# A change to a kernel

A Trainium2 kernel in raw Bass. Each change is traced through the code before it is run; then its result is given, and at the end why.

## The inputs

From the reference program:

~~~python
D_MODEL = 1024
BATCH = 1
SEQ = 1024
DEPTH = 1
CHUNK = 64
HEAD_DIM = 64
SB_HEADS = D_MODEL // 4 // HEAD_DIM
SB_WIDTH = SB_HEADS * HEAD_DIM
SB_BLOCK = 128
LRU_WIDTH = D_MODEL // 2
LRU_BLOCKS = 8
LRU_BLOCK_DIM = LRU_WIDTH // LRU_BLOCKS
LRU_C = 8.0
CONV_WIDTH = 4
SWA_HEADS = D_MODEL // 4 // HEAD_DIM
SWA_KV_HEADS = 2
SWA_GROUP = SWA_HEADS // SWA_KV_HEADS
SWA_WIDTH = SWA_HEADS * HEAD_DIM
SWA_KV_WIDTH = SWA_KV_HEADS * HEAD_DIM
WINDOW = 128
WINDOW_CHUNKS = WINDOW // CHUNK
REL_BUCKETS = 32
REL_MAX_DIST = 128
D_MIX = SB_WIDTH + LRU_WIDTH + SWA_WIDTH
D_IN = 3 * SB_WIDTH + 2 * LRU_WIDTH + SWA_WIDTH + 2 * SWA_KV_WIDTH
D_FF = 4 * D_MODEL
EPS = 1e-6
NEG_INF = -1e30
kernel_name = "hymba_style_sb_rglru_swa_encoder"
_drawn_inputs = setup_inputs
def setup_inputs(seed: int = 0) -> dict:
    key = jax.random.key(seed)
    ks = jax.random.split(key, 20)
    f32 = jnp.float32
    L = DEPTH
    def nrm(k, shape, scale):
        return jax.random.normal(k, shape, f32) * scale
    def gain(k, shape):
        return 1.0 + 0.05 * jax.random.normal(k, shape, f32)
    a0 = jax.random.uniform(ks[10], (L, LRU_WIDTH), f32, 0.9, 0.999)
    return {
        "x": jax.random.normal(ks[0], (BATCH, SEQ, D_MODEL), f32),
        "g_pre_mix": gain(ks[1], (L, D_MODEL)),
        "w_in": nrm(ks[2], (L, D_MODEL, D_IN), D_MODEL ** -0.5),
        "conv_w": nrm(ks[3], (L, CONV_WIDTH, LRU_WIDTH), CONV_WIDTH ** -0.5),
        "conv_b": nrm(ks[4], (L, LRU_WIDTH), 0.01),
        "lru_wa": nrm(ks[5], (L, LRU_BLOCKS, LRU_BLOCK_DIM, LRU_BLOCK_DIM), LRU_BLOCK_DIM ** -0.5),
        "lru_ba": nrm(ks[6], (L, LRU_WIDTH), 0.01),
        "lru_wx": nrm(ks[7], (L, LRU_BLOCKS, LRU_BLOCK_DIM, LRU_BLOCK_DIM), LRU_BLOCK_DIM ** -0.5),
        "lru_bx": nrm(ks[8], (L, LRU_WIDTH), 0.01),
        "lru_lambda": jnp.log(a0) - jnp.log1p(-a0),
        "swa_sinks": nrm(ks[9], (L, SWA_HEADS), 0.5),
        "rel_bias": nrm(ks[11], (REL_BUCKETS, SWA_HEADS), 0.5),
        "g_group": gain(ks[12], (L, D_MIX)),
        "w_out": nrm(ks[13], (L, D_MIX, D_MODEL), D_MIX ** -0.5),
        "g_post_mix": gain(ks[14], (L, D_MODEL)),
        "g_pre_mlp": gain(ks[15], (L, D_MODEL)),
        "w_ff_in": nrm(ks[16], (L, D_MODEL, D_FF), D_MODEL ** -0.5),
        "w_ff_out": nrm(ks[17], (L, D_FF, D_MODEL), D_FF ** -0.5),
        "g_post_mlp": gain(ks[18], (L, D_MODEL)),
    }
def setup_inputs(seed=0):
    import zlib
    import numpy as np
    out = dict(_drawn_inputs(seed))
    spreads = {}
    factors = {'lru_ba': 41.591, 'lru_bx': 29.392, 'swa_sinks': 200.0}
    for name, (base, spread) in spreads.items():
        noise = np.random.default_rng([zlib.crc32(name.encode()), seed]).standard_normal(out[name].shape)
        drawn = base * np.exp(spread * noise) if base else spread * noise
        out[name] = __import__('jax').numpy.asarray(drawn.astype(out[name].dtype))
    for name, factor in factors.items():
        out[name] = (out[name] * factor).astype(out[name].dtype)
    return out
~~~

## The kernel

This version passes the check below. Parts that the changes do not touch are left out, as marked.

~~~python
import math
from contextlib import ExitStack
import numpy as np
import concourse.bass as bass
from concourse import mybir
F32 = mybir.dt.float32
F32R = mybir.dt.float32r
U32 = mybir.dt.uint32
ALU = mybir.AluOpType
ACT = mybir.ActivationFunctionType
AX_X = mybir.AxisListType.X
P = 128
BANK = 512
S = 1024
D = 1024
HEAD = 64
CHUNK = 64
DFF = 4 * D
LRU_TILES = 4
EPS = 1e-6
NEG_INF = -1e30
SIGN = 0x80000000
LRU_C = 8.0
CONV_WIDTH = 4
# ... lines 25 to 27 left out
TOK = S // P
KD = D // P
HALVES = S // BANK
GRANULE = 256
IN_COLS = [768, 1024, 1280, 1536, 0, 256, 1792, 2048, 512]
N_IN = len(IN_COLS)
# ... lines 34 to 36 left out
CHUNK_FF = 1024
STAGES = 2 * DFF // CHUNK_FF
PRODUCTS = 7
P1, P2, P6, P5, P7, P3, P4 = range(PRODUCTS)
FRESH = (P1, P2, P5, P4)
A_SLOTS, B_SLOTS = 3, 4
COLUMNS = {"g_pre_mix": KD, "g_pre_mlp": KD, "g_group": KD, "conv_w": CONV_WIDTH * LRU_TILES,
           "conv_b": LRU_TILES, "lru_ba": LRU_TILES, "lru_bx": LRU_TILES, "lru_lambda": LRU_TILES}
# ... lines 45 to 54 left out
def encoder_layer(nc, x, w_in, lru_wa, lru_wx, swa_sinks, rel_bias, w_out, g_post_mix, w_ff_in,
# ... lines 56 to 58 left out
    with ExitStack() as ctx:
        K = 1024
        base = (nc.sbuf_base + 31) // 32 * 32
        ACT_AT, W_AT, STAGE_AT, Y_AT, X_AT, WORK_AT, CONST_AT = (
# ... lines 63 to 67 left out
        def const(name, width):
            t = at(name, [P, width], cursor[0])
            cursor[0] += (4 * width + 31) // 32 * 32
            return t
        def sem(name):
            return ctx.enter_context(nc.semaphore(name))
# ... lines 74 to 103 left out
        stage = at("stage", [P, 2, 1024], STAGE_AT)
# ... lines 105 to 114 left out
                      at("out_gained3", [P, 2, D], ACT_AT + 32 * K))
        work = at("work", [P, 6, S], WORK_AT)
# ... lines 117 to 123 stand in the diff
            columns_c[:, at:at + width] for at, width in zip(first, COLUMNS.values()))
        norm_x, eps_row = conv_w_c[:, 0:TOK], conv_w_c[:, TOK:2 * TOK]
# ... lines 126 to 132 stand in the diff
        sumsq_b = const("sumsq_b", TOK)
        var_b = const("var_b", TOK)
        var = const("var", 3 * TOK)
        ln_var = const("ln_var", 3 * TOK)
        rs0 = const("rs0", 3 * TOK)
        rs_t = const("rs_t", 3 * TOK)
        rstd = const("rstd", 3 * TOK)
# ... lines 140 to 147 left out
        rel_slide = work[0:CHUNK, 2, 0:4 * P].rearrange("p (h k) -> p h k", h=4)
        ps = ctx.enter_context(nc.psum_tensor("ps", [P, 8, BANK], F32))
        wt_slots = (work[:, 4, :], work[:, 5, :], rs_row)
        win_p = (work[:, 1, :], work[:, 3, :], sb_w[:, 2, :], sb_w[:, 3, :])
        win_bank = (4, 6, 0, 2)
        x_loaded = [sem(f"x_loaded{i}") for i in range(4)]
        xt_loaded = [sem(f"xt_loaded{i}") for i in range(len(XT_PARTS))]
# ... lines 155 to 160 stand in the diff
        tables_ready, flip_ready = sem("tables_ready"), sem("flip_ready")
        ident_ready = sem("ident_ready")
# ... lines 163 to 165 left out
        band_ready, band_copied = sem("band_ready"), sem("band_copied")
# ... lines 167 to 173 left out
        proj_ready, proj_copied = sem("proj_ready"), sem("proj_copied")
# ... lines 175 to 181 left out
        win_scores, win_max, win_exp, win_probs = (
            sem("win_scores"), sem("win_max"), sem("win_exp"), sem("win_probs"))
        turned_ready, turned_copied = sem("turned_ready"), sem("turned_copied")
        win_out, win_copied = sem("win_out"), sem("win_copied")
# ... lines 186 to 191 left out
        grp_sq, grp_sum, grp_var, grp_rs0, mix_hi, mix_lo = (
            sem("grp_sq"), sem("grp_sum"), sem("grp_var"), sem("grp_rs0"),
# ... lines 194 to 216 left out
        def proj_tile(g, n):
            if g < 4:
                return xr[:, 2 * g + n, :]
            if g == C_KV:
                return xr[:, 8 + n, :]
            return y[:, 2 * min(g - 4, 2) + n, :]
# ... lines 223 to 229 stand in the diff
        def w_slot(t, slot, kind):
            v = t[:, slot, :]
# ... lines 232 to 273 left out
        def slot_free(eng, g):
            if 2 <= g < N_IN + 2:
                eng.wait_ge(proj_ready, 4 * (g - 1))
            elif g >= N_IN + 2:
                eng.wait_ge(y_ready, banks_out(g - 1 - N_IN))
# ... lines 279 to 287 left out
        def win_piece(h, c=0):
            return 2 * h + c
# ... lines 290 to 293 left out
        def turned_slot(i):
            return wt_slots[i % 3]
# ... lines 296 to 306 left out
        N_PRODUCTS = PRODUCTS * STAGES
# ... lines 308 to 345 left out
        def _(sp):
            def half_granule(dst, src, piece, slot):
                if not (isinstance(piece, int) and piece < 2):
                    sp.wait_ge(w_lo_ready, piece - 1)
                sp.dma_start(dst, src).then_inc(stage_loaded[slot], 16)
            def load_in(g, w, col):
                for s in range(2):
                    half_granule(stage[:, s, :].rearrange("p (k n) -> p k n", k=4),
                                 w[BANK * s:BANK * (s + 1), bass.ds(col, GRANULE)]
                                 .rearrange("(k p) n -> p k n", p=P), 2 * g + s, s)
            def load_out(g, w, rows, col):
                for s in range(2):
# ... lines 358 to 363 stand in the diff
                sp.dma_start(xt[:, k0:k1, toks], x_turned[P * k0:P * k1, toks]
                             .rearrange("(k p) n -> p k n", p=P)).then_inc(xt_loaded[i], 16)
            def load_quarter(q):
                s, odd = divmod(q, 2)
                sp.dma_start(stage[:, s, BANK * odd:BANK * (odd + 1)]
# ... lines 369 to 371 left out
                    .then_inc(stage_loaded[s] if odd else quarter_loaded[s], 16)
# ... lines 373 to 386 left out
            sp.wait_ge(rel_copied, 1)
            sp.dma_start(rel_dram, rel_row).then_inc(rel_stored, 16)
# ... lines 389 to 396 stand in the diff
                    r = HEAD * (blk % 2)
                    sp.dma_start(gate_w[r:r + HEAD, m, blk // 2, r:r + HEAD], w[0, blk])\
                        .then_inc(gate_w_loaded, 16)
            for g in range(2, N_IN):
# ... lines 401 to 408 stand in the diff
                    .then_inc(xb_loaded[0], 16)
            sp.wait_ge(pv_done, len(UNITS))
            sp.dma_start(rs_row[:, :], g_post_mix.partition_broadcast(P)).then_inc(rows_loaded, 16)
            sp.wait_ge(mix_lo, KD)
            sp.wait_ge(grp_sq, KD)
            for i in range(4):
                sp.dma_start(work[:, i, :], x[0, P * (i + 4):P * (i + 5), :])\
                    .then_inc(xb_loaded[1], 16)
            def block_of(s, i, j):
                at_chunk = CHUNK_FF * (s // 2)
                if s % 2:
                    rows, cols = at_chunk + BANK * i, BANK * j
                    w = w_ff_out[0]
                else:
                    rows, cols = BANK * i, at_chunk + BANK * j
# ... lines 424 to 438 left out
            sp.dma_start(rs_row[:, :], g_post_mlp.partition_broadcast(P)).then_inc(rows_loaded, 16)
# ... lines 440 to 462 left out
        def _(pool):
            n = [0]
            def after(ins):
                n[0] += 1
                ins.then_inc(pool_step, 1)
                pool.wait_ge(pool_step, n[0])
# ... lines 469 to 526 left out
        def _(pe):
# ... lines 528 to 534 left out
            def first_granule(half):
                whi, wlo = w_slot(w_hi, 0, "in"), w_slot(w_lo, 0, "in")
                toks = slice(BANK * half, BANK * (half + 1))
                for k in range(KD):
                    pe.wait_ge(u_lo_ready, KD * half + k + 1)
                    if half == 0 and k % 2 == 0:
                        pe.wait_ge(w_lo_ready if k % 4 else quarter_lo, k // 4 + 1)
                    for n in range(2):
# ... lines 543 to 547 left out
                        if k == KD - 1:
                            mm.then_inc(proj_ready, 1)
            def feature_major(g, n, half):
                whi, wlo = w_slot(w_hi, g % 2, "in"), w_slot(w_lo, g % 2, "in")
                for k in range(KD):
                    cols = slice(P * n, P * (n + 1))
                    toks = slice(BANK * half, BANK * (half + 1))
                    mm = three_passes(ps[:, proj_bank(g, n, half), :],
# ... lines 556 to 558 left out
                mm.then_inc(proj_ready, 1)
            def spread_norms():
                pe.wait_ge(rstd_ready, 1)
                pe.wait_ge(tables_ready, 1)
                for i in range(TOK):
                    mm = nc.tensor.matmul(ps[:, 5 + 2 * (i // 4), P * (i % 4):P * (i % 4 + 1)],
                                          rstd[:, i:i + 1].to_broadcast([P, P]), ident[:, :],
                                          start=True, stop=True)
                mm.then_inc(rs_spread, 1)
            def token_major(slot, a_hi, a_lo, s, ks, bank, first=0, last=OUT_K - 1):
                whi, wlo = w_slot(w_hi, slot, "out"), w_slot(w_lo, slot, "out")
                for k in ks:
                    toks = slice(P * s, P * (s + 1))
                    mm = three_passes(ps[:, bank, :],
# ... lines 573 to 579 left out
            def gates(c):
                pe.wait_ge(conv_ready, c + 1)
# ... lines 582 to 588 stand in the diff
                    for half in range(HALVES):
                        mm = nc.tensor.matmul(ps[:, 4 + 2 * m + half, :], gate_w[:, m, c, :],
                                              work[:, 0, BANK * half:BANK * (half + 1)],
                                              start=True, stop=True)
                mm.then_inc(gates_ready, 1)
            def group_sums(grp, bank, squares):
                pe.wait_ge(sq_summed, grp + 1)
                for i in range(TOK):
                    mm = nc.tensor.matmul(ps[:, bank, i:i + 1], squares[:, P * i:P * (i + 1)],
# ... lines 598 to 624 stand in the diff
                if half == 0:
                    pe.wait_ge(rel_loaded, 32)
                    nc.tensor.matmul(ps[0:4, 4, 0:REL_SPAN + 1], rel_c[0:REL_BUCKETS, :], onehot_c,
                                     start=True, stop=True).then_inc(rel_summed, 1)
            for g in range(1, N_IN):
                pe.wait_ge(w_lo_ready, 2 * (g + 1))
                for half in range(HALVES):
                    for n in range(2):
# ... lines 633 to 637 left out
                        elif f >= 8:
                            pe.wait_ge(proj_copied, f - 7 if g == 2 else f - 3)
# ... lines 640 to 642 left out
                        if f == 8:
                            pe.wait_ge(proj_copied, 8)
                            pe.wait_ge(rel_back, 16)
                            nc.tensor.matmul(ps[:, 5, :], flip, work[0:CHUNK, 2, 0:4 * P],
                                             start=True, stop=True).then_inc(band_ready, 1)
                        if 4 * g + 2 * half + n in GATES_AFTER:
# ... lines 649 to 655 stand in the diff
            def turn_v(part):
                if part == 0:
                    pe.wait_ge(cv_copied, 2)
                for i in range(4 * part, 4 * part + 4):
                    if part and i % 2 == 0:
                        pe.wait_ge(v_copied, i // 2 - 1)
                    for a in range(2):
                        mm = nc.tensor.transpose(ps[:, 4 + i // 2 % 2, 256 * (i % 2) + P * a:
                                                    256 * (i % 2) + P * (a + 1)],
                                                 sv_t[a][:, P * i:P * (i + 1)], ident[:, :])
                mm.then_inc(v_turned, 1)
            def turn_cv():
                for i in range(TOK):
                    if i % 4 == 0:
                        pe.wait_ge(turned_copied, i // 4 + 1)
                    mm = nc.tensor.transpose(ps[:, 4 + i // 4, P * (i % 4):P * (i % 4 + 1)],
                                             cv_t[:, P * i:P * (i + 1)], ident[:, :])
                mm.then_inc(cv_turned, 1)
            def turn(i, c, n_blocks):
                for b in range(n_blocks):
                    mm = nc.tensor.transpose(ps[:, piece_bank(i), P * b:P * (b + 1)],
                                             c[:, P * b:P * (b + 1)], ident[:, :])
                mm.then_inc(turned_ready, 1)
            def window_turn(h):
                pe.wait_ge(win_probs, h + 1)
                for c in range(2):
                    i = win_piece(h, c)
                    if h == 2:
                        pe.wait_ge(v_copied, 4)
# ... lines 685 to 708 stand in the diff
                if u == 0:
                    pe.wait_ge(win_max, 4)
                else:
                    pe.wait_ge(left_ready, 2 * u)
                    pe.wait_ge(beta_ready, 2 * u)
                    if u == SPREAD_UNIT:
                        pe.wait_ge(grp_var, 2)
                for c in range(pieces(2 * u)):
                    cols = slice(BANK * c, min(BANK * (c + 1), keys(2 * u)))
                    for a in range(2):
                        rows = slice(HEAD * a, HEAD * (a + 1))
                        mm = nc.tensor.matmul(ps[:, 2 * a + c, 0:cols.stop - cols.start],
                                              sq_t[p][rows, P * t:P * (t + 1)],
                                              sk_t[p][rows, cols], start=True, stop=True)
                mm.then_inc(z_ready, 1)
            def head_turn(n):
                pe.wait_ge(w_ready, n + 1)
                for c in range(pieces(n)):
                    i = piece(n, c)
                    pe.wait_ge(turned_copied, i - 1)
                    stop = min(BANK * (c + 1), keys(n))
                    turn(i, sb_w[:, n % 4, BANK * c:stop], (stop - BANK * c) // P)
            def weighted(u):
# ... lines 732 to 734 left out
                pe.wait_ge(turned_copied, piece(2 * u + 2))
# ... lines 736 to 739 left out
                for j in range(t + 1):
                    for a in range(2):
                        mm = nc.tensor.matmul(
# ... lines 743 to 746 left out
                mm.then_inc(pv_done, 1)
            def recurrent_out(n, ks=range(OUT_K)):
                g, s = divmod(n, TOK)
                if s == 0 and ks[0] == 0:
                    pe.wait_ge(w_lo_ready, 2 * (N_IN + g + 1))
                if ks[0]:
                    pass
                elif n == 0:
                    pe.wait_ge(mix_lo, 4)
                    pe.wait_ge(turned_copied, 4)
                elif n < N_EARLY:
                    pe.wait_ge(row_copied, n)
                elif n == N_EARLY:
                    pe.wait_ge(row_copied, N_EARLY)
                else:
                    pe.wait_ge(turned_copied, piece(HEADS))
                mm = token_major((N_IN + g) % 2, f_hi, f_lo, s, ks, bank_out(n))
# ... lines 764 to 773 stand in the diff
            window_out(0, 1)
            turn_v(1)
            scores(0)
# ... lines 777 to 800 left out
            def turn_hidden_inputs(ts):
                for t in ts:
                    half, k = divmod(t, KD)
                    pe.wait_ge(hn_ready, 4 * (half + 1))
                    if t < 4:
                        pe.wait_ge(grp_var, 3)
# ... lines 807 to 814 left out
                    mm.then_inc(xt_ready, 1)
            for e, (s, g) in enumerate(OUT_ORDER):
# ... lines 817 to 819 left out
                if s == 0:
                    pe.wait_ge(w_lo_ready, 2 * (N_IN + g + 1))
                for i, k in enumerate((2, 0)):
# ... lines 823 to 825 left out
                    token_major((N_IN + g) % 2, act_hi, act_lo, s, (k, k + 1), bank_out(n + i),
                                first=k, last=k + 1).then_inc(y_ready, 1)
# ... lines 828 to 843 left out
            def product(s, i):
                n = PRODUCTS * s + i
                last = n == N_PRODUCTS - 1
                for kk in range(2):
# ... lines 848 to 858 left out
                    for k in range(2):
                        for t in range(4):
# ... lines 861 to 865 left out
                            if kk == 1 and k == 1 and t % 2:
                                mm.then_inc(product_done, 1)
                    if kk == 0:
                        mm.then_inc(half_done, 1)
                if last:
                    for t in range(4):
                        for kk in range(2):
                            for k in range(2):
                                mm = half_product(s, n, kk, k, t, i in FRESH)
                        mm.then_inc(product_done, 1)
# ... lines 876 to 882 left out
            for i, bank in BY_TENSOR.items():
# ... lines 884 to 889 left out
                for c in range(2):
                    mm = nc.tensor.matmul(ps[:, bank + c, :], rstd_diag[:, i, :],
                                          out_gained[0][:, i, BANK * c:BANK * (c + 1)],
                                          start=False, stop=True)
                mm.then_inc(sums_in_banks, 1)
        @block.scalar
        def _(act):
            n_step = [0]
            def after(ins):
                n_step[0] += 1
                ins.then_inc(act_step, 1)
                act.wait_ge(act_step, n_step[0])
            def round_weights(s, slot):
                nc.scalar.copy(w_hi[:, slot, 1024 * s:1024 * (s + 1)], stage[:, s, :])\
                    .then_inc(w_hi_ready, 1)
# ... lines 905 to 911 stand in the diff
                if n_squares[0]:
                    act.wait_ge(sumsq_ready, n_squares[0])
                n_squares[0] += 1
                nc.scalar.activation(junk, y[:, i, :] if rows is None else rows, ACT.Square,
                                     accum_out=sumsq[:, i:i + 1]).then_inc(sumsq_ready, 1)
            def first_rsqrt(cols, used):
# ... lines 918 to 921 left out
                after(nc.scalar.activation(ln_var[:, cols], sumsq[:, cols], ACT.Ln,
                                           scale=1.0 / D, bias=eps_c[:, :]))
                nc.scalar.activation(rs0[:, cols], ln_var[:, cols], ACT.Exp, scale=-0.5)\
                    .then_inc(rs0_ready, 1)
            def spread_copy():
                act.wait_ge(rs_spread, 1)
                for half in range(2):
                    ins = nc.scalar.copy(rs_row[:, BANK * half:BANK * (half + 1)],
                                         ps[:, 5 + 2 * half, :])
                ins.then_inc(rs_row_ready, 1)
            def group_rsqrt(grp):
                cols = slice(TOK * grp, TOK * (grp + 1))
                act.wait_ge(grp_var, grp + 1)
# ... lines 935 to 937 left out
            def round_inputs(part):
                half, k0, k1 = XT_PARTS[part]
                toks = slice(BANK * half, BANK * (half + 1))
                act.wait_ge(xt_loaded[part], 16)
                for k in range(k0, k1):
                    nc.scalar.activation(act_hi[:, k, toks], xt[:, k, toks], ACT.Copy,
                                         scale=g_pre_mix_c[:, k:k + 1]).then_inc(u_hi_ready, 1)
            def round_quarter(q):
                s, odd = divmod(q, 2)
                act.wait_ge(stage_loaded[s] if odd else quarter_loaded[s], 16)
# ... lines 948 to 961 left out
            nc.scalar.copy(rel_row, ps[0:4, 4, 0:REL_SPAN + 1]).then_inc(rel_copied, 1)
# ... lines 963 to 966 left out
            nc.scalar.activation(lam_t[:, :], lam_t[:, :], ACT.Ln, bias=1.0).then_inc(lam_ln, 1)
# ... lines 968 to 974 left out
            def recurrent(c):
                a, b, cc, dd, poly = (work[:, 0, :], xr[:, c, :], work[:, 1, :], work[:, 2, :],
                                      work[:, 4, :])
                act.wait_ge(gates_ready, c + 1)
                nc.scalar.activation(b, ps[:, 4:6, :], ACT.Sigmoid,
                                     bias=ba_c[:, c:c + 1]).then_inc(gate_sig, 1)
# ... lines 981 to 987 stand in the diff
                act.wait_ge(gelu_poly, c + 1)
                nc.scalar.activation(poly, poly, ACT.Sigmoid, scale=GELU_C).then_inc(gelu_sig, 1)
                act.wait_ge(gate_sig, 2 * c + 2)
                nc.scalar.activation(dd, b, ACT.Tanh, scale=decay_c[:, c:c + 1])\
# ... lines 992 to 997 left out
            def round_recurrent(k):
                nc.scalar.activation(f_hi[:, k, :], o_t[2 + k], ACT.Copy,
                                     scale=g_group_c[:, 2 + k:3 + k]).then_inc(mix_hi, 1)
# ... lines 1001 to 1007 stand in the diff
                if g == N_IN - 1:
                    act.wait_ge(lru_done, LRU_TILES)
                    for c in range(LRU_TILES):
                        nc.scalar.activation(work[:, c, :], o_t[2 + c], ACT.Square)\
# ... lines 1012 to 1017 left out
            def window_value_copies():
                act.wait_ge(cv_turned, 1)
                for b in range(2):
                    nc.scalar.copy(cvtok[:, 4 * b:4 * b + 4, :], ps[:, 4 + b, :]).then_inc(cv_copied, 1)
            def window_exp(h):
                act.wait_ge(win_max, h + 1)
                for i in range(TOK):
                    own = win_p[h][:, P * i:P * (i + 1)]
                    ins = nc.scalar.activation(own, own, ACT.Exp,
                                               bias=m_row[:, TOK * h + i:TOK * h + i + 1],
                                               accum_out=den[:, TOK * h + i:TOK * h + i + 1])
# ... lines 1029 to 1035 stand in the diff
                if n == 0:
                    act.wait_ge(grp_rstd, 1)
                dst = (y_early if s < 4 else y)[:, s, BANK * g:BANK * (g + 1)]
                nc.scalar.activation(dst, ps[:, bank_out(n), :], ACT.Copy,
                                     scale=rstd[:, s:s + 1]).then_inc(row_copied, 1)
            def window_copies(h):
                if h == 3:
                    act.wait_ge(win_out, 2)
                for c in range(2):
# ... lines 1045 to 1053 stand in the diff
                act.wait_ge(z_ready, u + 1)
                z = ps[:, 2 * a:2 * a + 2, :].rearrange("p b n -> p (b n)")[:, 0:keys(n)]
                if n >= 3:
                    act.wait_ge(w_ready, n - 2)
                nc.scalar.activation(sb_r[n % 3][:, 0:keys(n)], z, ACT.Sigmoid, scale=-1.0)\
                    .then_inc(left_ready, 1)
                if n >= 2:
                    act.wait_ge(turned_ready, win_piece(n + 1) if n < 4 else piece(n - 3))
                nc.scalar.activation(sb_w[:, n % 4, 0:keys(n)], z, ACT.Sigmoid)\
                    .then_inc(beta_ready, 1)
            def turned_copies(n):
                if n == 0 or n == 1:
                    act.wait_ge(win_out, 2 + 2 * n)
                elif n >= 3:
                    act.wait_ge(pv_done, (n - 3) // 2 + 1)
                for c in range(pieces(n)):
                    stop = min(BANK * (c + 1), keys(n))
                    act.wait_ge(turned_ready, piece(n, c) + 1)
                    nc.scalar.copy(turned_slot(n + 4)[:, BANK * c:stop],
                                   ps[:, piece_bank(piece(n, c)), 0:stop - BANK * c])\
                        .then_inc(turned_copied, 1)
            def round_group(k, at_k):
                nc.scalar.activation(act_hi[:, at_k, :], o_t[k], ACT.Copy,
                                     scale=g_group_c[:, k:k + 1]).then_inc(mix_hi, 1)
# ... lines 1078 to 1314 left out
        def _(dve):
            n_step = [0]
            def after(ins):
                n_step[0] += 1
                ins.then_inc(dve_step, 1)
                dve.wait_ge(dve_step, n_step[0])
# ... lines 1321 to 1342 left out
            def group_variance(grp, bank):
                cols = slice(TOK * grp, TOK * (grp + 1))
                dve.wait_ge(grp_sum, grp + 1)
                nc.vector.tensor_scalar(var[:, cols], ps[:, bank, 0:TOK],
                                        1.0 / (P * len(GROUPS[grp])), EPS, ALU.mult, ALU.add)\
                    .then_inc(grp_var, 1)
            def group_rsqrt(grp):
                dve.wait_ge(grp_rs0, grp + 1)
                newton(slice(TOK * grp, TOK * (grp + 1))).then_inc(grp_rstd, 1)
# ... lines 1352 to 1361 left out
            def rest_quarter(q):
# ... lines 1363 to 1365 left out
                nc.vector.tensor_tensor(w_lo[:, 0, cols], stage[:, s, BANK * odd:BANK * (odd + 1)],
                                        w_hi[:, 0, cols].bitcast(F32), ALU.subtract)\
                    .then_inc(w_lo_ready if odd else quarter_lo, 1)
# ... lines 1369 to 1383 left out
            after(nc.vector.tensor_scalar(neg_decay_c[:, :], decay_c[:, :], -LRU_C, None, ALU.mult))
            nc.vector.tensor_scalar(decay_c[:, :], decay_c[:, :], LRU_C, None,
                                    ALU.mult).then_inc(lam_done, 1)
            rsqrt(slice(0, TOK), 1)
            dve.wait_ge(rs_row_ready, 1)
            def convolution(c):
# ... lines 1390 to 1396 stand in the diff
                    return conv_w_c[:, LRU_TILES * w + c:LRU_TILES * w + c + 1]
                ins = nc.vector.tensor_scalar(a, r, tap(CONV_WIDTH - 1), conv_b_c[:, c:c + 1],
                                              ALU.mult, ALU.add)
                for lag in range(1, CONV_WIDTH):
                    after(ins)
                    ins = nc.vector.scalar_tensor_tensor(
                        out=a[:, lag:], in0=r[:, 0:S - lag], scalar=tap(CONV_WIDTH - 1 - lag),
                        in1=a[:, lag:], op0=ALU.mult, op1=ALU.add)
                ins.then_inc(conv_ready, 1)
# ... lines 1406 to 1414 left out
            def recurrent_scan(c):
# ... lines 1416 to 1422 left out
                after(nc.vector.tensor_tensor_scan(a, b, dd, 0.0, ALU.mult, ALU.add))
                dve.wait_ge(gelu_used, c + 1)
                nc.vector.tensor_tensor(gate, gate, a, ALU.mult).then_inc(lru_done, 1)
            def copy_scaled(g, half, n):
                dve.wait_ge(proj_ready, 4 * g + 2 * half + n + 1)
                toks = slice(BANK * half, BANK * (half + 1))
                src = ps[:, proj_bank(g, n, half), :]
                scale = SCALE if g in (4, CQ) else 1.0
                if g != CQ:
# ... lines 1432 to 1439 stand in the diff
                                                         op1=ALU.mult)
                ins.then_inc(proj_copied, 1)
            def rest_group(n, k, hi, lo, at_k):
                dve.wait_ge(mix_hi, n + 1)
                nc.vector.scalar_tensor_tensor(
                    out=lo[:, at_k, :], in0=o_t[k], scalar=g_group_c[:, k:k + 1],
# ... lines 1446 to 1449 left out
            def shift_v():
                dve.wait_ge(cv_copied, 2)
                nc.vector.memset(cvshift[0:CHUNK, 0, :], 0.0).then_inc(cv_shifted, 1)
# ... lines 1453 to 1456 left out
            def value_copies(part):
                dve.wait_ge(v_turned, part + 1)
                for b in range(2):
                    nc.vector.tensor_copy(vtok[:, 4 * part + 2 * b:4 * part + 2 * b + 2, :],
                                          ps[:, 4 + b, :].rearrange("p (i n) -> p i n", i=2))\
                        .then_inc(v_copied, 1)
            def window_max(h):
# ... lines 1464 to 1487 stand in the diff
                d = den[:, TOK * h:TOK * (h + 1)]
                dve.wait_ge(win_exp, 2 * h + 2)
                after(nc.vector.tensor_tensor(d, d, sink_e[:, TOK * h:TOK * (h + 1)], ALU.add))
                after(nc.vector.reciprocal(d, d))
                nc.vector.tensor_tensor(s, s, d.unsqueeze(2).to_broadcast([P, TOK, P]),
# ... lines 1493 to 1518 left out
            def backward(t, first, n):
                last = t[:, first + n - 1:first + n]
# ... lines 1521 to 1767 left out
            def final_tile(i):
                nc.vector.scalar_tensor_tensor(out=y[:, i, :], in0=out_gained[i // 2][:, i % 2, :],
                                               scalar=rstd[:, i:i + 1],
                                               in1=h_back[i // 4][:, i % 4, :],
                                               op0=ALU.mult, op1=ALU.add).then_inc(out_ready, 1)
# ... lines 1773 to 1824 left out
                summed_gained(i)
                final(i)
# ... lines 1827 to 1833 stand in the diff
def kernel(**inputs):
    import concourse.bacc as bacc
# ... lines 1836 to 1838 left out
    more = laid_out(inputs)
# ... lines 1840 to 1848 left out
~~~

## The check

Each version is built for the chip and then run in the instruction-level simulator with its race detector on. The run must end, and the outputs must be finite and agree with the reference within bounds. A version can fail by a data race, a semaphore race, a deadlock, NaN or inf, wrong values, a read of memory that it has not written, or a refusal by the build. The simulator fills memory that was never written with NaN and refuses most reads of bytes that still belong to an earlier tile. The race detector takes semaphore waits and drains, with what follows from them, as order. Queue order serves between TensorE's matmuls and transposes, except in the row-tile case below; on another engine it does not order a compute instruction's write after an earlier compute instruction's read, whatever the distance. It also counts as data races, when nothing orders them, two engines on one PSUM bank and 32-partition quadrant, reads included; two matmuls from different row tiles of one tiling mode into one bank and quadrant; and two Pool instructions in which different Q7 cores both read or both write the same 16 partitions, the cores being counted from each operand's start partition. A wait on an engine's compute instruction covers its earlier compute instructions. Most reads of SBUF or PSUM bytes last written under another tensor's name are refused, padding included.

## Change 1, to the kernel above

~~~diff
--- before.py
+++ after.py
@@ -117,7 +117,7 @@
         ident = const("ident", P)
         ones = const("ones", 1)
         rs_row = const("rs_row", S)
-        bias_band = const("bias_band", 4 * P)
+        bias_band = const("bias_band", 2 * P)
         columns_c = const("columns_c", sum(COLUMNS.values()))
         first = [sum(list(COLUMNS.values())[:i]) for i in range(len(COLUMNS))]
         g_pre_mix_c, g_pre_mlp_c, g_group_c, conv_w_c, conv_b_c, ba_c, bx_c, lam_c = (
@@ -126,7 +126,7 @@
         lru_cols = const("lru_cols", 3 * LRU_TILES)
         lam_t, decay_c, neg_decay_c = (
             lru_cols[:, LRU_TILES * i:LRU_TILES * (i + 1)] for i in range(3))
-        sink_c = const("sink_c", 4)
+        sink_c = const("sink_c", 2)
         rel_c = const("rel_c", 4)
         eps_c = const("eps_c", 1)
         sumsq = const("sumsq", TOK)
@@ -155,6 +155,7 @@
         columns_loaded, rel_loaded, sinks_loaded = (
             sem("columns_loaded"), sem("rel_loaded"), sem("sinks_loaded"))
         stage_loaded = [sem(f"stage_loaded{i}") for i in range(2)]
+        window_w_loaded = sem("window_w_loaded")
         w_hi_ready, w_lo_ready = sem("w_hi_ready"), sem("w_lo_ready")
         quarter_loaded = [sem(f"quarter_loaded{i}") for i in range(2)]
         quarter_hi, quarter_lo = sem("quarter_hi"), sem("quarter_lo")
@@ -223,7 +224,7 @@
         sq_t = [y[:, 0, :], y[:, 1, :]]
         sk_t = [y[:, 2, :], y[:, 3, :]]
         sv_t = [y[:, 4, :], y[:, 5, :]]
-        cq_t = [y[:, 6, :], y[:, 7, :]]
+        cq_t = y[:, 6:8, :]
         ck_t, cv_t = xr[:, 8, :], xr[:, 9, :]
         o_t = [work[:, 0, :], work[:, 1, :], *[xr[:, 4 + c, :] for c in range(LRU_TILES)],
                work[:, 2, :], work[:, 3, :]]
@@ -358,6 +359,17 @@
                     half_granule(stage[:, s, :].rearrange("p (k n) -> p k n", k=2),
                                  w[bass.ds(rows[s], 2 * P), col:col + BANK]
                                  .rearrange("(k p) n -> p k n", p=P), 2 * g + s, s)
+            def load_out_by_group(g, w, col):
+                half_granule(stage[:, 0, :].rearrange("p (k n) -> p k n", k=2),
+                             w[0:2 * P, col:col + BANK].rearrange("(k p) n -> p k n", p=P),
+                             2 * g, 0)
+                sp.wait_ge(w_lo_ready, 2 * g)
+                for kv in range(2):
+                    sp.dma_start(stage[HEAD * kv:HEAD * (kv + 1), 1, :]
+                                 .rearrange("p (k n) -> p k n", k=2),
+                                 w[P * (6 + kv):P * (7 + kv), col:col + BANK]
+                                 .rearrange("(k p) n -> p k n", p=HEAD))\
+                        .then_inc(window_w_loaded, 16)
             def load_turned(i):
                 half, k0, k1 = XT_PARTS[i]
                 toks = slice(BANK * half, BANK * (half + 1))
@@ -389,8 +401,11 @@
             sp.wait_ge(rel_stored, 16)
             sliding = bass.AP(rel_dram.tensor, 0, [[1, CHUNK], [REL_SPAN + 1, 4], [1, P]])
             sp.dma_start(rel_slide, sliding).then_inc(rel_back, 16)
-            sp.dma_start(sink_c[:, :], swa_sinks.partition_broadcast(P))\
-                .then_inc(sinks_loaded, 16)
+            for h in range(4):
+                kv, a = divmod(h, 2)
+                sp.dma_start(sink_c[HEAD * a:HEAD * (a + 1), kv:kv + 1],
+                             swa_sinks[:, h:h + 1].partition_broadcast(HEAD))\
+                    .then_inc(sinks_loaded, 16)
             sp.wait_ge(gate_w_zero, 1)
             for m, w in enumerate((lru_wa, lru_wx)):
                 for blk in range(2 * LRU_TILES):
@@ -401,8 +416,8 @@
                 load_in(g, w_in[0], IN_COLS[g])
             for n in range(2):
                 load_out(N_IN + n, w_out[0], (2 * P, 4 * P), 512 * n)
-            load_out(N_IN + 2, w_out[0], (0, 6 * P), 0)
-            load_out(N_IN + 3, w_out[0], (0, 6 * P), 512)
+            load_out_by_group(N_IN + 2, w_out[0], 0)
+            load_out_by_group(N_IN + 3, w_out[0], 512)
             sp.wait_ge(turned_ready, piece(HEADS))
             for i in range(4):
                 sp.dma_start(x_again[:, i, :], x[0, P * i:P * (i + 1), :])\
@@ -582,7 +597,7 @@
                 if c == 0:
                     pe.wait_ge(proj_copied, 8)
                     pe.wait_ge(gate_w_loaded, 16 * 16)
-                    pe.wait_ge(band_copied, 1)
+                    pe.wait_ge(band_copied, 2)
                 else:
                     pe.wait_ge(gate_sig, 2 * c)
                 for m in range(2):
@@ -598,27 +613,24 @@
                                           ones[:, :], start=i == 0, stop=True,
                                           skip_group_check=True)
                 mm.then_inc(grp_sum, 1)
-            def window_scores(h):
-                kv, qt = h // 2, cq_t[h % 2]
-                rows = slice(HEAD * kv, HEAD * (kv + 1))
-                b = win_bank[h]
-                if h < 2:
+            def window_scores(part):
+                if part == 0:
                     pe.wait_ge(proj_copied, 4 * (C_KV + 1))
                     pe.wait_ge(gate_sig, 2 * LRU_TILES)
-                elif h == 2:
-                    pe.wait_ge(proj_copied, 4 * N_IN - 1)
-                    pe.wait_ge(grp_var, 1)
                 else:
                     pe.wait_ge(proj_copied, 4 * N_IN)
-                for c in range(2 * TOK):
-                    i, e = divmod(c, 2)
+                    pe.wait_ge(grp_var, 1)
+                for i in range(TOK):
+                    c = TOK * part + i
                     lo = max(0, CHUNK * (c - 1))
                     off = P - min(P, CHUNK * (c + 1) - lo)
-                    mm = nc.tensor.matmul(
-                        ps[CHUNK * e:CHUNK * (e + 1), b + i // 4,
-                           P * (i % 4) + off:P * (i % 4 + 1)],
-                        qt[rows, CHUNK * c:CHUNK * (c + 1)], ck_t[rows, lo:CHUNK * (c + 1)],
-                        start=True, stop=True)
+                    for kv in range(2):
+                        rows = slice(HEAD * kv, HEAD * (kv + 1))
+                        mm = nc.tensor.matmul(
+                            ps[:, win_bank[2 * part + kv] + i // 4,
+                               P * (i % 4) + off:P * (i % 4 + 1)],
+                            cq_t[rows, :, CHUNK * c:CHUNK * (c + 1)],
+                            ck_t[rows, lo:CHUNK * (c + 1)], start=True, stop=True)
                 mm.then_inc(win_scores, 1)
             for half in range(HALVES):
                 first_granule(half)
@@ -649,7 +661,6 @@
                             gates(GATES_AFTER.index(4 * g + 2 * half + n))
                         if f == 4 * N_IN - 4:
                             window_scores(0)
-                            window_scores(1)
                         if f == 4 * N_IN - 2:
                             pe.wait_ge(proj_copied, 4 * N_IN - 3)
                             group_sums(0, 0, work[:, 0, :])
@@ -685,24 +696,23 @@
                     elif h == 3:
                         pe.wait_ge(turned_copied, i - 1)
                     turn(i, win_p[h][:, BANK * c:BANK * (c + 1)], 4)
-            def window_out(kv, half):
-                n = 2 * kv + half
-                pe.wait_ge(turned_copied, win_piece(2 * kv + 1, half) + 1)
+            def window_out(part, half):
+                n = 2 * part + half
+                pe.wait_ge(turned_copied, win_piece(2 * part + 1, half) + 1)
                 if n == 0:
                     pe.wait_ge(cv_shifted, 3)
                     pe.wait_ge(turned_copied, 4)
                 else:
                     pe.wait_ge(win_copied, n)
-                for c in range(TOK * half, TOK * (half + 1)):
-                    i, e = divmod(c, 2)
+                for j in range(4):
+                    i, e = divmod(4 * n + j, 2)
                     v = cvtok if e else cvshift
-                    for a in range(2):
-                        at_query = slice(P * i + CHUNK * e, P * i + CHUNK * (e + 1))
-                        mm = nc.tensor.matmul(
-                            ps[HEAD * a:HEAD * (a + 1), 6,
-                               P * (i % 4) + CHUNK * e:P * (i % 4) + CHUNK * (e + 1)],
-                            v[:, i, HEAD * kv:HEAD * (kv + 1)],
-                            turned_slot(2 * kv + a)[:, at_query], start=True, stop=True)
+                    at_chunk = slice(P * (4 * half + j), P * (4 * half + j + 1))
+                    for kv in range(2):
+                        rows = slice(HEAD * kv, HEAD * (kv + 1))
+                        mm = nc.tensor.matmul(ps[rows, 6, P * j:P * (j + 1)], v[:, i, rows],
+                                              turned_slot(2 * part + kv)[:, at_chunk],
+                                              start=True, stop=True)
                 mm.then_inc(win_out, 1)
             def scores(u):
                 p, t = UNITS[u]
@@ -764,10 +774,9 @@
                 if ks[-1] == OUT_K - 1:
                     mm.then_inc(y_ready, 1)
             window_turn(0)
-            window_scores(2)
+            window_scores(1)
             window_turn(1)
             turn_cv()
-            window_scores(3)
             turn_v(0)
             window_out(0, 0)
             recurrent_out(0)
@@ -905,7 +914,10 @@
             def split_hi(g, slot):
                 slot_free(act, g)
                 for s in range(2):
-                    act.wait_ge(stage_loaded[s], 16 * (g + 1))
+                    if s and g >= N_IN + 2:
+                        act.wait_ge(window_w_loaded, 32 * (g - N_IN - 1))
+                    else:
+                        act.wait_ge(stage_loaded[s], 16 * (g + 1))
                     round_weights(s, slot)
             n_squares = [0]
             def squares(i, junk, rows=None):
@@ -981,7 +993,7 @@
                 if c:
                     act.wait_ge(lru_done, c)
                 else:
-                    act.wait_ge(band_copied, 1)
+                    act.wait_ge(band_copied, 2)
                     act.wait_ge(lam_done, 1)
                 nc.scalar.activation(cc, ps[:, 6:8, :], ACT.Sigmoid,
                                      bias=bx_c[:, c:c + 1]).then_inc(gate_sig, 1)
@@ -1001,7 +1013,11 @@
             for g in range(N_IN):
                 if g == 2:
                     act.wait_ge(band_ready, 1)
-                    nc.scalar.copy(bias_band[:, :], ps[:, 5, :]).then_inc(band_copied, 1)
+                    by_head = ps[:, 5, :].rearrange("p (v a k) -> p v a k", v=2, a=2)
+                    for a in range(2):
+                        rows = slice(HEAD * a, HEAD * (a + 1))
+                        nc.scalar.copy(bias_band[rows, :].rearrange("p (v k) -> p v k", v=2),
+                                       by_head[rows, :, a, :]).then_inc(band_copied, 1)
                 for c in range(LRU_TILES):
                     if GATES_AFTER[c] // 4 == g:
                         recurrent(c)
@@ -1029,7 +1045,7 @@
                 ins.then_inc(win_exp, 1)
                 nc.scalar.activation(sink_e[:, TOK * h:TOK * (h + 1)],
                                      m_row[:, TOK * h:TOK * (h + 1)], ACT.Exp,
-                                     bias=sink_c[:, h:h + 1]).then_inc(win_exp, 1)
+                                     bias=sink_c[:, h % 2:h % 2 + 1]).then_inc(win_exp, 1)
             def recurrent_row(n):
                 g, s = divmod(n, TOK)
                 act.wait_ge(y_ready, n + 1)
@@ -1045,9 +1061,12 @@
                     act.wait_ge(turned_ready, win_piece(h, c) + 1)
                     nc.scalar.copy(turned_slot(h)[:, BANK * c:BANK * (c + 1)],
                                    ps[:, piece_bank(win_piece(h, c)), :]).then_inc(turned_copied, 1)
-            def window_output(kv, half):
-                act.wait_ge(win_out, 2 * kv + half + 1)
-                nc.scalar.copy(o_t[6 + kv][:, BANK * half:BANK * (half + 1)], ps[:, 6, :])\
+            def window_output(part, half):
+                n = 2 * part + half
+                act.wait_ge(win_out, n + 1)
+                nc.scalar.copy(work[:, 2:4, 2 * P * n:2 * P * (n + 1)]
+                               .rearrange("p a (c q) -> p a c q", q=CHUNK),
+                               ps[:, 6, :].rearrange("p (c a q) -> p a c q", a=2, q=CHUNK))\
                     .then_inc(win_copied, 1)
             def weights(n):
                 u, a = divmod(n, 2)
@@ -1390,7 +1409,7 @@
                 a, r = work[:, 0, :], xr[:, c, :]
                 dve.wait_ge(proj_copied, tile_copied(c // 2, c % 2))
                 if c == 0:
-                    dve.wait_ge(band_copied, 1)
+                    dve.wait_ge(band_copied, 2)
                 else:
                     dve.wait_ge(lru_done, c)
                 def tap(w):
@@ -1432,8 +1451,8 @@
                     parts = [(proj_tile(g, n)[:, toks], slice(0, P))]
                 else:
                     rows = slice(HEAD * n, HEAD * (n + 1))
-                    parts = [(cq_t[0][rows, toks], slice(0, HEAD)),
-                             (cq_t[1][rows, toks], slice(HEAD, P))]
+                    parts = [(cq_t[rows, 0, toks], slice(0, HEAD)),
+                             (cq_t[rows, 1, toks], slice(HEAD, P))]
                 for dst, rows in parts:
                     ins = nc.vector.scalar_tensor_tensor(out=dst, in0=src[rows, :], scalar=scale,
                                                          in1=rs_row[rows, toks], op0=ALU.mult,
@@ -1464,24 +1483,24 @@
                 b = win_bank[h]
                 s = win_p[h].rearrange("p (i k) -> p i k", k=P)
                 m = m_row[:, TOK * h:TOK * (h + 1)]
-                dve.wait_ge(win_scores, h + 1)
+                dve.wait_ge(win_scores, h // 2 + 1)
                 if h == 0:
-                    dve.wait_ge(sinks_loaded, 16)
+                    dve.wait_ge(sinks_loaded, 64)
                     dve.wait_ge(sq_summed, 1)
-                band = bias_band[:, P * h:P * (h + 1)].unsqueeze(1)
+                band = bias_band[:, P * (h % 2):P * (h % 2 + 1)].unsqueeze(1)
                 scores = ps[:, b:b + 2, :].rearrange("p b n -> p (b n)")\
                     .rearrange("p (i k) -> p i k", k=P)
                 if h == 0:
-                    dve.wait_ge(band_copied, 1)
-                nc.vector.memset(s[0:CHUNK, 0, 0:CHUNK], NEG_INF)
-                nc.vector.tensor_tensor(s[0:CHUNK, 0, CHUNK:P], scores[0:CHUNK, 0, CHUNK:P],
-                                        band[0:CHUNK, 0, CHUNK:P], ALU.add)
-                nc.vector.tensor_tensor(s[CHUNK:P, 0, :], scores[CHUNK:P, 0, :],
-                                        band[CHUNK:P, 0, :], ALU.add)
-                after(nc.vector.tensor_tensor(s[:, 1:, :], scores[:, 1:, :],
-                                              band.to_broadcast([P, TOK - 1, P]), ALU.add))
+                    dve.wait_ge(band_copied, 2)
+                first = int(h < 2)
+                if first:
+                    nc.vector.memset(s[:, 0, 0:CHUNK], NEG_INF)
+                    nc.vector.tensor_tensor(s[:, 0, CHUNK:P], scores[:, 0, CHUNK:P],
+                                            band[:, 0, CHUNK:P], ALU.add)
+                after(nc.vector.tensor_tensor(s[:, first:, :], scores[:, first:, :],
+                                              band.to_broadcast([P, TOK - first, P]), ALU.add))
                 after(nc.vector.tensor_reduce(m, s, AX_X, ALU.max))
-                nc.vector.tensor_scalar(m, m, sink_c[:, h:h + 1], -1.0, ALU.max, ALU.mult)\
+                nc.vector.tensor_scalar(m, m, sink_c[:, h % 2:h % 2 + 1], -1.0, ALU.max, ALU.mult)\
                     .then_inc(win_max, 1)
             def window_norm(h):
                 s = win_p[h].rearrange("p (i k) -> p i k", k=P)
@@ -1827,7 +1846,13 @@
 INPUTS = ["x", "w_in", "lru_wa", "lru_wx", "swa_sinks", "rel_bias", "w_out", "g_post_mix", "w_ff_in",
           "w_ff_out", "g_post_mlp"]
 def laid_out(inputs):
-    by_partition = [np.asarray(inputs[name])[0].reshape(-1, P).T for name in COLUMNS]
+    def in_tiles(name):
+        v = np.asarray(inputs[name])[0].reshape(-1, P)
+        if name == "g_group":
+            last = v[-2:].reshape(2, 2, HEAD).transpose(1, 0, 2).reshape(2, P)
+            v = np.concatenate([v[:-2], last])
+        return v.T
+    by_partition = [in_tiles(name) for name in COLUMNS]
     return {"onehot": bucket_onehot(),
             "x_turned": np.ascontiguousarray(np.asarray(inputs["x"])[0].T),
             "columns": np.ascontiguousarray(np.concatenate(by_partition, axis=1))}
~~~

### Trace

1. Hunks in order.
   - `bias_band` goes from 512 to 256 columns, `sink_c` from 4 to 2.
   - Semaphore `window_w_loaded` is new.
   - `cq_t` becomes the view `y[:, 6:8, :]`.
   - `load_out_by_group` replaces `load_out` for g = 11 and 12.
   - The sinks arrive in four DMAs.
   - `band_copied` waits go from 1 to 2 in gates, recurrent, convolution and window_max.
   - `window_scores` runs by sequence half (part), with both query heads in one stationary operand. There are two calls in place of four.
   - `window_out` puts kv on partitions and the head pair on columns of bank 6.
   - `split_hi` waits on the new semaphore for slot 1.
   - The band copy is made in two halves. `window_exp` takes sink column `h % 2`.
   - `window_output` writes `work[:, 2:4, ...]`.
   - `window_max` has a new first-chunk case. The host permutes `g_group`.

2. Space and padding. `bias_band` shrinks by 1024 bytes per partition. `sink_c` is 8 bytes rounded to 32, as 16 was. The constants after `bias_band` move down only through the cursor.

3. Scores shapes. The stationary operand `cq_t[rows, :, 64c:64c+64]` is 64 partitions by 2 by 64, so 128 columns. The output is 128 partitions, row 64a+q. Partition stepping is dim 0 only. Head 2kv+a sits in slot a, rows 64kv, because `parts` writes `cq_t[rows, 0, toks]` from src 0:64 and slot 1 from 64:128 with n = kv. That agrees. The Trainium skill does not forbid a two-dimensional stationary pattern; it describes operands as start plus step/count pairs up to 4-D.

4. Loop by hand, part 0. i=0: c=0, lo=0, off=64, columns 64:128. i=1: lo=0, off=0, columns 128:256. i=7: c=7, lo=384, bank +1, columns 384:512. Part 1, i=0: c=8, lo=448, keys 448:576, off=0. All widths match.

5. Do two row tiles meet in one bank? kv=0 uses rows 0:64 and banks 4,5 (part 1: 0,1). kv=1 uses rows 64:128 and banks 6,7 (part 1: 2,3). `win_bank[2 * part + kv]` keeps them apart, so neither the PSUM rule nor a collision arises.

6. Banks 2,3 are now written before `window_turn(1)`. Their last users are the projections of g=8, and `pe.wait_ge(proj_copied, 4 * N_IN)` covers all 36. `grp_var, 1` covers bank 0's sums. The next writer, `scores(0)`, waits `win_max, 4`. Could waiting for 36 instead of 35 hang? The 36th copy would have to sit behind DVE work that needs `win_scores` 2 or `window_turn(1)`. The DVE call order is left out. All 36 projections are already issued by then, so no printed cycle exists.

7. `win_scores` reaches 2. DVE waits h//2+1 = 1,1,2,2. No printed wait asks for more.

8. window_max. For h<2 the memset fills `s[:, 0, 0:64]`, the add fills 64:128, and the rest is chunks 1..7. The unwritten PSUM at chunk 0 columns 0:64 is never read. For h=2,3 `first` is 0 and all eight chunks have been written by PE. One `after` covers the earlier instructions on the queue before the reduce.

9. Band. `ps[:, 5, :]` holds head 2v+a at (v a k). Rows 64a take `by_head[rows, :, a, :]`, giving columns v*128+k. DVE indexes `P * (h % 2)`, which is kv. The old code used the same 128 columns for odd and even chunks on upper and lower partitions, both over keys starting at c-1. The flip matrix itself is left out, so it must already carry the same band in both halves. Two increments meet all four waits of 2.

10. Sinks. h = 0..3 gives (kv,a) = (0,0),(0,1),(1,0),(1,1), filling partitions 64a of column kv. Four times 16 is 64, and DVE waits the full 64, so no partial count is used. ACT reads `sink_c` after `win_max`, which follows that wait.

11. window_out. n = 2part+half, chunk 4n+j. For n=0, j=0: i=0, e=0, cvshift, slot columns 0:128. For n=1, j=3: chunk 7, i=3, e=1, cvtok, columns 896:1024. For n=3, j=3: chunk 15, i=7, e=1. `v[:, i, rows]` has 64 columns and the output is partitions 64kv of bank 6. Contraction uses all rows, so there is one row tile and the column tiles fall in different quadrants. Piece 2(2part+1)+half is awaited. Slot 3%3=0 is refilled only after `win_out, 2`.

12. The new writes reach `work[:, 3, 0:256]` at n=0, and `win_p[1]` is `work[:, 3, :]`. Is it still being read? `window_out(0, 0)` waits `turned_copied, 4`, so pieces 2 and 3, the transposes of `win_p[1]`, are finished. ACT writes only after `win_out` 1. That closes the write-after-read, and DVE's norm precedes `win_probs` 2. `work[:, 2]` had been read by the square sums before `sq_summed` 1, which window_max(0) awaited.

13. Layout of the copy. Source (c a q) with c=4; destination a, then columns 256n+64c+q. n=3 ends at 1024. Both sides have three free dims, SBUF fp32 out. Tile 6+a holds kv on partitions. A consumer of `o_t[6]` that starts at `win_copied` 2 would now read half-old data. Those consumers are left out, so no fault can be shown.

14. Weights and gain. Stage partition 64kv+d, k=a receives row 128(6+kv)+64a+d, which is head 2kv+a, matching tile 6+a. The gain transpose (kv,a,d) to (a,kv,d) gives the same order. The group's mean square does not change under the permutation.

15. Staging order. For g=11, slot 0 waits `w_lo_ready` 21 (2g-1) and slot 1 waits 22, the values half_granule would give. ACT waits 32 at g=11 and 64 at g=12. The g=12 slot-1 DMAs are issued only after `w_lo_ready` 24, which follows ACT's use of the first pair, so the DMA page's warning about two transfers sharing a count does not bite. `stage_loaded[1]` now ends 32 lower. Would a later feed-forward wait count it? The feed-forward load lines are left out. The printed `block_of` moves 512-wide blocks, and `A_SLOTS, B_SLOTS` suggest separate buffers, though nothing printed settles it.

16. Weighing. No printed line fails. The riskiest new access is the write of `work[:, 3]` over `win_p[1]`, closed by `pe.wait_ge(turned_copied, 4)`. The remaining risk is in unseen waits on `win_copied`, `stage_loaded[1]` and the DVE order. The forecast is a pass.

Verdict before the run: it passes the check (chance of passing: 80 in 100).

### Result

The version was refused by the build.

~~~text
AssertionError: matmul: the stationary operand (lhsT) lowers to [[8192, 64], [1024, 2], [1, 64]], which must be a [K, M] pattern with exactly one free dimension (got 3 dims including the partition dim); slice or rearrange lhsT so its free dims merge (the compiler back end: "RHS AP can only have one free dimension")
  line 1871, in kernel: encoder_layer(nc, *args, out)
  line 541, in encoder_layer: @block.tensor
  line 663, in _: window_scores(0)
  line 629, in window_scores: mm = nc.tensor.matmul(
~~~

## Trying a fix

The message says that the `lhsT` of the first matmul in `window_scores(0)` has free dims `[1024, 2]` and `[1, 64]`, where one is allowed. The change set this off with `cq_t = y[:, 6:8, :]` and `cq_t[rows, :, CHUNK * c:CHUNK * (c + 1)]`: the two heads' 64 queries of a chunk lie 1024 elements apart, so the dims cannot merge. Step 3 accepted that pattern. A repair can keep both heads in one operand and put their queries side by side. The 2048 columns can be ordered chunk, head, query, so that chunk c is columns 128c to 128c+127. `copy_scaled` can write that order directly, which needs no extra buffer or copy. Its sources then get the same chunk split. The other changed stationary operand, `v[:, i, rows]`, already has one free dim.

~~~diff
--- before.py
+++ after.py
@@ -225,5 +225,6 @@
         sk_t = [y[:, 2, :], y[:, 3, :]]
         sv_t = [y[:, 4, :], y[:, 5, :]]
-        cq_t = y[:, 6:8, :]
+        cq_t = y[:, 6:8, :].rearrange("p a n -> p (a n)")
+        cq_by_head = cq_t.rearrange("p (c a q) -> p c a q", a=2, q=CHUNK)
         ck_t, cv_t = xr[:, 8, :], xr[:, 9, :]
         o_t = [work[:, 0, :], work[:, 1, :], *[xr[:, 4 + c, :] for c in range(LRU_TILES)],
@@ -630,5 +631,5 @@
                             ps[:, win_bank[2 * part + kv] + i // 4,
                                P * (i % 4) + off:P * (i % 4 + 1)],
-                            cq_t[rows, :, CHUNK * c:CHUNK * (c + 1)],
+                            cq_t[rows, P * c:P * (c + 1)],
                             ck_t[rows, lo:CHUNK * (c + 1)], start=True, stop=True)
                 mm.then_inc(win_scores, 1)
@@ -1449,13 +1450,17 @@
                 scale = SCALE if g in (4, CQ) else 1.0
                 if g != CQ:
-                    parts = [(proj_tile(g, n)[:, toks], slice(0, P))]
+                    parts = [(proj_tile(g, n)[:, toks].rearrange("p (c q) -> p c q", q=CHUNK),
+                              slice(0, P))]
                 else:
                     rows = slice(HEAD * n, HEAD * (n + 1))
-                    parts = [(cq_t[rows, 0, toks], slice(0, HEAD)),
-                             (cq_t[rows, 1, toks], slice(HEAD, P))]
+                    chunks = slice(TOK * half, TOK * (half + 1))
+                    parts = [(cq_by_head[rows, chunks, 0, :], slice(0, HEAD)),
+                             (cq_by_head[rows, chunks, 1, :], slice(HEAD, P))]
                 for dst, rows in parts:
-                    ins = nc.vector.scalar_tensor_tensor(out=dst, in0=src[rows, :], scalar=scale,
-                                                         in1=rs_row[rows, toks], op0=ALU.mult,
-                                                         op1=ALU.mult)
+                    ins = nc.vector.scalar_tensor_tensor(
+                        out=dst, in0=src[rows, :].rearrange("p (c q) -> p c q", q=CHUNK),
+                        scalar=scale,
+                        in1=rs_row[rows, toks].rearrange("p (c q) -> p c q", q=CHUNK),
+                        op0=ALU.mult, op1=ALU.mult)
                 ins.then_inc(proj_copied, 1)
             def rest_group(n, k, hi, lo, at_k):
~~~

Each stationary operand becomes 64 partitions by one run of 128 columns, still ordered head then query. A half of the sequence fills eight chunks, 1024 columns, so the two halves cover all 2048. Instruction and semaphore counts stay the same, and `proj_copied` 32 still precedes the first scores. The new views could meet a shape rule. The larger risk is a second fault that the refusal hid, in left-out feed-forward waits on `stage_loaded` or readers of `o_t[6]`. Chance of passing: 77 in 100.

The patched version passed the check.

The run confirms that the flat operand builds and that the whole change passes; the patched version was not run on a chip. The patch cures the fault and keeps both heads in one matmul, with no wait added and no part of the change given up. The split views of the tiles other than `CQ` name the same elements in the same order and were not needed for the cure. The forecast's worry about left-out feed-forward waits and readers of `o_t[6]` did not come true in this run.

## Why change 1 failed

The deciding rule comes from the message: the free dimensions of a stationary operand must merge into one. Two of them that each count more than one merge only where the outer step equals the inner count times the inner step. Here that would be 64 * 1 = 64 elements between the heads. The Trainium skill's page on SBUF describes operands in general, as a start with step and count pairs in a 4-D layout; the build is narrower for lhsT.

Before the change, `qt[rows, CHUNK * c:CHUNK * (c + 1)]` took one head at a time, so its 64 queries were a single run.

On a chip. The build refuses this version, so no program exists and nothing reaches a chip.

The trace in hindsight. Step 3 went wrong. It wrote out the exact operand, "64 partitions by 2 by 64, so 128 columns", and took the general 4-D layout of operands to settle the weight side of a matmul. Not finding a rule against a pattern does not show that the build accepts it.

The printed code gave a warning. The head step of 1024 over runs of 64 cannot collapse, while the other stationary operands whose slices are printed take a single run of columns or a one-column broadcast, such as `sq_t[p][rows, P * t:P * (t + 1)]` and `rstd[:, i:i + 1].to_broadcast([P, P])`. The new form was unproven and deserved to be named the riskiest access.

Step 16 instead ranked the write over `win_p[1]` first and said that no printed line fails, which is false. The offsets in step 4, the chunks in step 11 and the semaphore values in step 15 hold, and the patched version keeps them.

To carry over. When a change batches two heads into one matmul by widening lhsT, write the stationary operand as step and count pairs and check that its free dimensions merge into one. If two free dimensions of lhsT that each count more than one do not merge, because the outer step is not the inner count times the inner step, the data can be stored in merged order, by its producer or by a copy, or the heads can keep separate matmuls.
